# A change to a kernel

A Trainium2 kernel in Tile. Each change is traced through the code before it is run; then its result is given, and at the end why.

## The inputs

From the reference program:

~~~python
D_MODEL = 2048
BATCH = 1
SEQ = 256
DEPTH = 2
N_A = DEPTH // 2
N_B = DEPTH - N_A
M_HEADS = 8
M_QK_DIM = D_MODEL // 2 // M_HEADS
M_V_DIM = D_MODEL // M_HEADS
M_CHUNK = 64
GATE_SOFTCAP = 15.0
M_HQK = M_HEADS * M_QK_DIM
M_HV = M_HEADS * M_V_DIM
M_SPLITS = (M_HQK, 2 * M_HQK, 2 * M_HQK + M_HV, 2 * M_HQK + 2 * M_HV, 2 * M_HQK + 2 * M_HV + M_HEADS)
M_IN_COLS = 2 * M_HQK + 2 * M_HV + 2 * M_HEADS
A_HEADS = 8
A_QK_DIM = D_MODEL // (2 * A_HEADS)
A_V_DIM = 2 * A_QK_DIM
A_HQK = A_HEADS * 2 * A_QK_DIM
A_HV = A_HEADS * A_V_DIM
ROPE_DIM = A_QK_DIM // 4
ROPE_THETA = 500000.0
Q_BLOCK = 128
D_FF = ((8 * D_MODEL // 3 + 255) // 256) * 256
CONV_W = 3
EPS = 1e-6
kernel_name = "yoco_mlstm_diffattn_convffn"
_drawn_inputs = setup_inputs
def setup_inputs(seed: int = 0) -> dict:
    key = jax.random.key(seed)
    ks = jax.random.split(key, 32)
    f32 = jnp.float32
    nrm = lambda k, shape, scale: jax.random.normal(k, shape, f32) * scale
    gain = lambda k, shape: 1.0 + 0.05 * jax.random.normal(k, shape, f32)
    x = jax.random.normal(ks[0], (BATCH, SEQ, D_MODEL), f32)
    offset = jax.random.randint(ks[1], (BATCH, 1), 0, 4096, dtype=jnp.int32)
    positions = offset + jnp.arange(SEQ, dtype=jnp.int32)[None, :]
    fbias = jnp.linspace(3.0, 6.0, M_HEADS, dtype=f32)[None, :] + 0.1 * jax.random.normal(ks[5], (N_A, M_HEADS), f32)
    return {
        "x": x,
        "positions": positions,
        "a_norm": gain(ks[2], (N_A, D_MODEL)),
        "m_w_in": nrm(ks[3], (N_A, D_MODEL, M_IN_COLS), D_MODEL ** -0.5),
        "m_b_igate": nrm(ks[4], (N_A, M_HEADS), 0.1),
        "m_b_fgate": fbias,
        "m_w_hnorm": gain(ks[6], (N_A, M_HEADS, M_V_DIM)),
        "m_w_out": nrm(ks[7], (N_A, M_HV, D_MODEL), M_HV ** -0.5),
        "kv_norm": gain(ks[8], (D_MODEL,)),
        "w_kv": nrm(ks[9], (D_MODEL, A_HQK + A_HV), D_MODEL ** -0.5),
        "b_norm": gain(ks[10], (N_B, D_MODEL)),
        "w_q": nrm(ks[11], (N_B, D_MODEL, A_HQK), D_MODEL ** -0.5),
        "lam_q1": nrm(ks[12], (N_B, A_QK_DIM), 0.1),
        "lam_k1": nrm(ks[13], (N_B, A_QK_DIM), 0.1),
        "lam_q2": nrm(ks[14], (N_B, A_QK_DIM), 0.1),
        "lam_k2": nrm(ks[15], (N_B, A_QK_DIM), 0.1),
        "subln": gain(ks[16], (N_B, A_V_DIM)),
        "w_o": nrm(ks[17], (N_B, A_HV, D_MODEL), A_HV ** -0.5),
        "f_norm": gain(ks[18], (DEPTH, D_MODEL)),
        "w_up": nrm(ks[19], (DEPTH, D_MODEL, 2 * D_FF), D_MODEL ** -0.5),
        "conv_w": nrm(ks[20], (DEPTH, CONV_W, 2 * D_FF), CONV_W ** -0.5),
        "conv_b": nrm(ks[21], (DEPTH, 2 * D_FF), 0.01),
        "w_down": nrm(ks[22], (DEPTH, D_FF, D_MODEL), D_FF ** -0.5),
        "final_norm": gain(ks[23], (D_MODEL,)),
    }
def setup_inputs(seed=0):
    import zlib
    import numpy as np
    out = dict(_drawn_inputs(seed))
    spreads = {}
    factors = {'m_b_igate': 64.0, 'conv_b': 5.132}
    for name, (base, spread) in spreads.items():
        noise = np.random.default_rng([zlib.crc32(name.encode()), seed]).standard_normal(out[name].shape)
        drawn = base * np.exp(spread * noise) if base else spread * noise
        out[name] = __import__('jax').numpy.asarray(drawn.astype(out[name].dtype))
    for name, factor in factors.items():
        out[name] = (out[name] * factor).astype(out[name].dtype)
    return out
~~~

## The kernel

This version passes the check below. Parts that the changes do not touch are left out, as marked.

~~~python
import heapq
import math
from contextlib import ExitStack, contextmanager
import concourse.bass as bass
import concourse.tile as tile
from concourse import mybir
from concourse.masks import make_identity
from concourse._compat import with_exitstack
F32 = mybir.dt.float32
F32R = mybir.dt.float32r
BF16 = mybir.dt.bfloat16
I32 = mybir.dt.int32
AF = mybir.ActivationFunctionType
ALU = mybir.AluOpType
AX = mybir.AxisListType
PSUM = bass.MemoryType.PSUM
P = 128
D = 2048
T = 256
KD = D // P
HEADS = 8
QK = 128
VD = 256
HQK = HEADS * QK
HV = HEADS * VD
AQK = 2 * HEADS * QK
D_FF = 5632
FT = D_FF // P
CAP = 15.0
EPS = 1e-6
SCALE = QK ** -0.5
LAMBDA_INIT = 0.8 - 0.6 * math.exp(-0.3)
NEG = -1e30
G = 512
NG = D // G
RAW = 4
MIXED = (8, 16)
HL = 5
WARM, WARM_X = 28, 24
X_AT = (0, 2, 3, 5, 6, 8, 9)
SQ_AT = (6, 8, 10, 12)
CW = 256
WCOLS = 2048
INV_FREQ = [
    1.0, 0.44036659598350525, 0.1939227432012558, 0.08539710193872452,
    0.03760603070259094, 0.016560440883040428, 0.007292664609849453, 0.0032114461064338684,
    0.0014142135623842478, 0.0006227724370546639, 0.00027424818836152554, 0.00012076973507646471,
    5.3182957344688475e-05, 2.34199997066753e-05, 1.0313385246263351e-05, 4.541670477919979e-06,
]
def two_pi_parts(times):
    left, parts = 2.0 * math.pi * times, []
    for _ in range(2):
        unit = 2.0 ** (math.floor(math.log2(left)) - 10)
        parts.append(math.floor(left / unit) * unit)
        left -= parts[-1]
    return parts + [left]
@with_exitstack
def trunk(
    ctx: ExitStack,
    tc: tile.TileContext,
    freq, x, positions, a_norm, m_w_in, m_b_igate, m_b_fgate, m_w_hnorm, m_w_out,
    kv_norm, w_kv, b_norm, w_q, lam_q1, lam_k1, lam_q2, lam_k2, subln, w_o,
    f_norm, w_up, conv_w, conv_b, w_down, final_norm, out,
):
    nc = tc.nc
    act, dve, pool, pe = nc.scalar, nc.vector, nc.gpsimd, nc.tensor
    const = ctx.enter_context(tc.tile_pool(name="const", bufs=1))
    resid = ctx.enter_context(tc.tile_pool(name="resid", bufs=1))
    big = ctx.enter_context(tc.tile_pool(name="big", bufs=47))
    wpool = ctx.enter_context(tc.tile_pool(name="wpool", bufs=3))
    work = ctx.enter_context(tc.tile_pool(name="work", bufs=2))
    acc_ps = ctx.enter_context(tc.tile_pool(name="acc_ps", bufs=4, space=PSUM))
    sm_ps = ctx.enter_context(tc.tile_pool(name="sm_ps", bufs=4, space=PSUM))
    def block(dt, name, width=T):
        b = big.tile([P, 2 * T + 4], dt, tag="block", name=name)
        return b[:, :width], b[:, width:2 * width], b[:, :2 * width]
    def tmp(name, rows=P, dt=F32):
        return work.tile([rows, T], dt, tag="tmp", name=name, bufs=10)
    def small_ps(name):
        return sm_ps.tile([P, 512], F32, tag="sm", name=name)
    @contextmanager
    def as_written():
        traced = nc.cur_bb.bb.instructions
        before = {i.name for i in traced}
        yield
        last = {}
        for i in traced:
            if i.engine in (act.engine, dve.engine, pe.engine):
                if i.name not in before and i.engine in last:
                    tc.add_manual_dep(i, last[i.engine], mybir.DependencyInfo(mybir.DependencyClass.NoSync, mybir.DependencyReason.DATA), reason="as_written")
                last[i.engine] = i.name
    waiting, clock, loads = [], [0, 0], []
    def later(granules, fn):
        clock[1] += 1
        heapq.heappush(waiting, (clock[0] + granules, clock[1], fn))
    def tick():
        clock[0] += 1
        while waiting and waiting[0][0] <= clock[0]:
            heapq.heappop(waiting)[2]()
    warm, warm_ps = const.tile([P, P], BF16, name="warm"), small_ps("warm_ps")
    dve.memset(warm, 1.0)
    def keep_warm(n):
        for _ in range(n):
            done = pe.matmul(warm_ps[:, :P], warm, warm, start=True, stop=True)
        return done
    keep_warm(WARM)
    tc.keep_in_program_order(act.activation(work.tile([P, 1], F32, name="ahead", bufs=2), warm[:, 0:1], AF.Identity))
    ident = const.tile([P, P], F32, name="ident")
    make_identity(nc, ident)
    ident_r = const.tile([P, P], F32R, name="ident_r")
    dve.tensor_copy(ident_r, ident)
    both_r = const.tile([P, HEADS], F32R, name="both_r")
    dve.tensor_tensor(both_r, ident[:, :HEADS], ident[:, 32:32 + HEADS], op=ALU.add)
    ident_b = const.tile([P, P], BF16, name="ident_b")
    make_identity(nc, ident_b)
    ones = const.tile([P, P], F32, name="ones")
    pool.memset(ones, 1.0)
    half_pi = const.tile([P, 1], F32, name="half_pi")
    pool.memset(half_pi, math.pi / 2)
    mask_a = const.tile([P, 2 * P], BF16, name="mask_a")
    mask_s = const.tile([P, 2 * P], BF16, name="mask_s")
    for m, sign in ((mask_a, 1), (mask_s, -1)):
        pool.memset(m, 0.0)
        m = m.rearrange("p (a c) -> p a c", a=2)
        pool.affine_select(out=m, in_=m, pattern=[[0, 2], [-sign, P]], compare_op=ALU.is_ge, fill=NEG, base=0, channel_multiplier=sign)
    def rows_of(ap):
        return ap.rearrange("(r c) -> r c", c=P)
    def columns(sources, name, dma=None):
        n = sum(s.shape[0] for s in sources)
        cols = const.tile([P, n], F32, name=name)
        at = 0
        for s in sources:
            for r0 in range(0, s.shape[0], P):
                r = min(P, s.shape[0] - r0)
                rows = work.tile([P, P], F32, tag="rows", name="rows")
                (dma or nc.sync).dma_start(rows[:r], s[r0:r0 + r])
                ps = small_ps("cols_ps")
                pe.transpose(ps[:, :r], rows[:r, :], ident[:r, :r])
                dve.tensor_copy(cols[:, at:at + r], ps[:, :r])
                at += r
        return cols
    gain_a = columns([rows_of(a_norm[0])], "gain_a", nc.scalar)
    gate_b = const.tile([40, 1], F32, name="gate_b")
    pool.memset(gate_b, 0.0)
    half_h = const.tile([P, KD], F32, name="half_h")
    sub_g = const.tile([P, 2], F32, name="sub_g")
    ones_row = const.tile([40, T], F32, name="ones_row")
    pool.memset(ones_row, 1.0)
    G_KV, G_B, G_F0, G_F1, G_OUT, G_H, G_SUB, G_LAM = 0, 16, 32, 48, 64, 80, 96, 98
    gains = const.tile([P, 102], F32, name="gains")
    rows = const.tile([P, P], F32, name="rows")
    def parameters_in():
        with tc.issue_after(loads[-1].ins):
            parameter_loads()
    def parameter_loads():
        at = 0
        for a in (rows_of(kv_norm), rows_of(b_norm[0]), rows_of(f_norm[0]), rows_of(f_norm[1]), rows_of(final_norm),
                  rows_of(m_w_hnorm[0].rearrange("h v -> (h v)")), rows_of(subln[0]), lam_q1, lam_k1, lam_q2, lam_k2):
            nc.sync.dma_start(rows[at:at + a.shape[0]], a)
            at += a.shape[0]
    def gate_biases_in():
        with tc.issue_after(loads[-1].ins):
            nc.sync.dma_start(gate_b[0:8], m_b_igate.rearrange("o h -> h o"))
            nc.sync.dma_start(gate_b[32:40], m_b_fgate.rearrange("o h -> h o"))
    def parameters():
        ps = small_ps("cols_ps")
        pe.transpose(ps[:, :102], rows[:102, :], ident[:102, :102])
        dve.tensor_copy(gains, ps[:, :102])
        dve.tensor_scalar(half_h, gains[:, G_H:G_H + KD], 0.5, None, op0=ALU.mult)
        dve.tensor_scalar(sub_g, gains[:, G_SUB:G_SUB + 2], 1.0 - LAMBDA_INIT, None, op0=ALU.mult)
    stream = resid.tile([P, 2, D], F32, name="stream")
    class Norm:
        def __init__(self, gain_cols, name):
            self.cols, self.name = gain_cols, name
            self.r = self.rt = None
            self.kept = {}
            self.sets = [[None] * KD for _ in gain_cols]
            self.parts = work.tile([P, 2, NG], F32, tag="parts", name=f"parts_{name}")
        def squares(self, g):
            for t in range(2):
                act.activation(tmp("sq").bitcast(BF16), stream[:, t, g * G:(g + 1) * G], AF.Square, accum_out=self.parts[:, t, g:g + 1])
        def operands(self, i):
            ps = small_ps("turn_ps")
            for c in range(2):
                for t in range(2):
                    pe.transpose(ps[:, c * T + t * P:c * T + (t + 1) * P], stream[:, t, (i + c) * P:(i + c + 1) * P], ident)
            self.scaled(0, i, ps)
            if len(self.cols) > 1:
                self.kept[i] = block(F32, f"kept{i}")[2]
                act.activation(self.kept[i], ps, AF.Copy)
        def scaled(self, n, i, turned):
            cols, at = self.cols[n]
            for c in range(2):
                self.sets[n][i + c] = scaled_split(turned[:, c * T:(c + 1) * T], cols[:, at + i + c:at + i + c + 1], f"x_{self.name}_{i + c}")
        def second(self, i):
            self.scaled(1, i, self.kept.pop(i))
        def add(self, g):
            self.squares(g)
            for i in range(2):
                later(1, lambda i=i: self.operands(4 * g + 2 * i))
        def rstd(self, after=1):
            with tc.high_priority():
                v = work.tile([P, 2], F32, tag="v2", name="v2")
                dve.tensor_reduce(v, self.parts, axis=AX.X, op=ALU.add)
                dve.tensor_scalar(v, v, 1.0 / D, EPS, op0=ALU.mult, op1=ALU.add)
                self.rt = rsqrt(v, "rt", dve)
            later(after, self.spread)
        def spread(self):
            with tc.high_priority():
                ps = spread(self.rt)
                self.r = work.tile([P, T], F32, tag="rstd", name=f"rstd_{self.name}")
                dve.tensor_copy(self.r, ps[:, :T])
    def rsqrt(v, name, eng):
        i = work.tile([P, 2], I32, tag="rs_i", name="rs_i")
        u = work.tile([P, 2], F32, tag="rs_u", name="rs_u")
        y = work.tile([P, 2], F32, tag=name, name=name, bufs=3)
        dve.tensor_scalar(i, v.bitcast(I32), 1, None, op0=ALU.logical_shift_right)
        dve.tensor_scalar(y.bitcast(I32), i, -1.0, float(0x5F3759DF), op0=ALU.mult, op1=ALU.add)
        for _ in range(3):
            if eng is dve:
                eng.tensor_tensor(u, y, y, op=ALU.mult)
                eng.scalar_tensor_tensor(u, u, -0.5, v, op0=ALU.mult, op1=ALU.mult)
# ... lines 223 to 227 left out
            eng.tensor_tensor(y, y, u, op=ALU.mult)
        return y
    def spread(y):
        h = work.tile([P, 2], F32R, tag="sp_h", name="sp_h")
        l = work.tile([P, 2], F32R, tag="sp_l", name="sp_l")
        dve.tensor_copy(h, y)
        dve.tensor_tensor(l, y, h.bitcast(F32), op=ALU.subtract)
        ps = small_ps("spread_ps")
        for t in range(2):
            cs = slice(t * P, (t + 1) * P)
            pe.matmul(ps[:, cs], h[:, t:t + 1].broadcast_to([P, P]), ident_r, start=True, stop=False)
            pe.matmul(ps[:, cs], l[:, t:t + 1].broadcast_to([P, P]), ident_r, start=False, stop=True)
        return ps
    def split(value, name):
        h, l, hl = block(F32R, name)
        act.activation(h, value, AF.Copy)
        dve.tensor_tensor(l, value, h.bitcast(F32), op=ALU.subtract)
        return h, l, hl
    def scaled_split(ps, scale, name, width=T):
        h, l, hl = block(F32R, name, width)
        act.activation(h[:, :T], ps, AF.Identity, scale=scale)
        dve.scalar_tensor_tensor(l[:, :T], ps, scale, h[:, :T].bitcast(F32), op0=ALU.mult, op1=ALU.subtract)
        return h, l, hl
    spare = {}
    def split_weights(p, h_at, name):
        h, l, _ = block(F32R, f"{name}{h_at}")
        if h_at % 2 == 0:
            spare[name] = block(F32R, f"{name}{h_at}_2")
        hl = spare[name][h_at % 2]
        parts = ((h, l, slice(0, T)), (hl[:, :P], hl[:, P:], slice(T, T + P)))
        for a, _, cs in parts:
            act.activation(a, p[:, cs], AF.Copy)
        for a, b, cs in parts:
            dve.tensor_tensor(b, p[:, cs], a.bitcast(F32), op=ALU.subtract)
        return (h[:, :P], l[:, :P]), (h[:, P:], l[:, P:]), (hl[:, :P], hl[:, P:])
    def weighted(v, p):
        banks = []
        for t in range(2):
            ps = small_ps("val_ps")
            for s in range(t + 1):
                ph, pl = p[t + s]
                vh, vl, _ = v[s]
                for o, (a, b) in enumerate(((ph, vh), (ph, vl), (pl, vh))):
                    pe.matmul(ps[:, :vh.shape[1]], a, b, start=(s == 0 and o == 0), stop=(s == t and o == 2))
            banks.append(ps[:, :vh.shape[1]])
        return banks
    def squares(banks):
        m = work.tile([P, 2], F32, tag="ms", name="ms", bufs=3)
        for t, ps in enumerate(banks):
            act.activation(tmp("sq"), ps[:, :T], AF.Square, accum_out=m[:, t:t + 1])
        return m
    def normed_rows(banks, y, rows):
        for t, ps in enumerate(banks):
            act.activation(rows[t], ps[:, :T], AF.Identity, scale=y[:, t:t + 1])
        return rows
    def turn(rows, name):
        ps = small_ps(name)
        for n in range(2):
            for t in range(2):
                at = n * T + t * P
                pe.transpose(ps[:, at:at + P], rows[t][:, n * P:(n + 1) * P], ident)
        return ps
    def granule(w, c0, cw, k0, kn, raws, j, own=True):
        kc, hc = WCOLS // cw, WCOLS // cw // 2
        at, hc = k0 % kc, min(hc, kn - k0)
        if at == 0:
            raws[j] = wpool.tile([P, kc, cw], F32, tag="raw", name="raw", bufs=RAW)
            n = min(kc, kn - k0)
            loads.append(nc.sync.dma_start(raws[j][:, :n], w[k0 * P:(k0 + n) * P, c0:c0 + cw].rearrange("(k p) n -> p k n", p=P)))
        part = raws[j][:, at:at + hc]
        if not own:
            pairs = [block(F32R, "w2")[:2] for _ in range(hc)]
            for i, (h, l) in enumerate(pairs):
                act.activation(h, part[:, i], AF.Copy)
                dve.tensor_tensor(l, part[:, i], h.bitcast(F32), op=ALU.subtract)
            return pairs
        w2 = wpool.tile([P, WCOLS // cw // 2, 2, cw], F32R, tag="w2", name="w2", bufs=HL)
        act.activation(w2[:, :hc, 0], part, AF.Copy)
        dve.tensor_tensor(w2[:, :hc, 1], part, w2[:, :hc, 0].bitcast(F32), op=ALU.subtract)
        return [(w2[:, i, 0], w2[:, i, 1]) for i in range(hc)]
    def in_order(kn, hc, groups, lead, held=1):
        starts, groups = list(range(0, kn, hc)), list(groups)
        order = [(j, k) for j in groups[:lead] for k in starts[:-held]] + [(j, k) for j in groups[:lead] for k in starts[-held:]]
        return order + [(j, k) for j in groups[lead:] for k in starts], starts[-1]
    def gemm(xs, w, col0, pairs, evac, lead=1, narrow=()):
        kn = len(xs)
        order, last = in_order(kn, 4, pairs, lead)
        raws, accs = {}, {}
        for j, k0 in order:
            if k0 == 0:
                accs[j] = [acc_ps.tile([P, 2 * T], F32, tag="acc", name="acc") for _ in range(2)]
            ps = accs[j]
            halves = granule(w, col0 + j * CW, CW, k0, kn, raws, j)
            wide = j not in narrow
            for i, (wh, wl) in enumerate(halves):
                k = k0 + i
                xh, xl, xhl = xs[k]
                for n in range(2):
# ... lines 326 to 331 left out
                    for o, (a, b, to) in enumerate(ops):
                        pe.matmul(to, a, b, start=(k == 0 and o == 0), stop=(k == kn - 1 and o == len(ops) - 1))
            if k0 == last:
                done = accs.pop(j)
                if wide:
                    for p in done:
                        low = tmp("low")
                        act.activation(low, p[:, T:], AF.Copy)
                        dve.tensor_tensor(p[:, :T], p[:, :T], low, op=ALU.add)
                evac(j, [p[:, :T] for p in done])
            tick()
    def gemm_tokens(xs, w, col0, groups, evac, cw=G, lead=1):
        kn, hc = len(xs), WCOLS // cw // 2
        order, last = in_order(kn, hc, groups, lead, held=4 // hc)
        raws, accs = {}, {}
        for j, k0 in order:
            if k0 == 0:
                accs[j] = [acc_ps.tile([P, 2 * T], F32, tag="acc", name="acc")[:, :cw] for _ in range(2)]
            ps = accs[j]
            for i, (wh, wl) in enumerate(granule(w, col0 + j * cw, cw, k0, kn, raws, j)):
                k = k0 + i
                xh, xl, _ = xs[k]
                for t in range(2):
                    s = slice(t * P, (t + 1) * P)
                    for o, (a, b) in enumerate(((xh, wh), (xl, wh), (xh, wl))):
                        pe.matmul(ps[t], a[:, s], b, start=(k == 0 and o == 0), stop=(k == kn - 1 and o == 2))
            if k0 == last:
                evac(j, accs.pop(j))
            tick()
    def sevenths(w, c0, k0, j, raws):
        raw = wpool.tile([P, 4, G], F32, tag="raw", name="raw", bufs=RAW)
        loads.append(nc.sync.dma_start(raw, w[k0 * P:(k0 + 4) * P, c0:c0 + G].rearrange("(k p) n -> p k n", p=P)))
        b = raw.rearrange("p (a k) (c n) -> p a (k c) n", a=2, c=2)
        d = wpool.tile([P, 2, 4, T], F32, tag="raw", name="diff", bufs=RAW)
        dve.tensor_tensor(d[:, :, 0:2], b[:, :, 0:1].broadcast_to([P, 2, 2, T]), b[:, :, 1:3], op=ALU.subtract)
        dve.tensor_tensor(d[:, :, 2], b[:, :, 2], d[:, :, 0], op=ALU.subtract)
        dve.tensor_tensor(d[:, :, 3], b[:, :, 3], d[:, :, 2], op=ALU.subtract)
        pairs = []
        for a in range(2):
            out = []
            for src in (b[:, a, 1:4], d[:, a]):
                n = src.shape[1]
                w2 = wpool.tile([P, 4, 2, T], F32R, tag="w2", name="w2", bufs=HL)
                act.activation(w2[:, :n, 0], src, AF.Copy)
                dve.tensor_tensor(w2[:, :n, 1], src, w2[:, :n, 0].bitcast(F32), op=ALU.subtract)
                out += [(w2[:, i, 0], w2[:, i, 1]) for i in range(n)]
            pairs.append(out)
        return pairs
    def gemm_sevenths(xs, mixed, w, groups, evac, at):
        kn, raws = len(xs), {}
        last = max(mixed)
        for g in groups:
            a, b = (acc_ps.tile([P, 2 * T], F32, tag="acc", name="acc") for _ in range(2))
            c = d = None
            k0 = 0
            while k0 < kn:
                if k0 in at:
                    if c is None:
                        c, d = small_ps("mix"), small_ps("mix")
                    parts = sevenths(w, g * G, k0, g, raws)
                    for p, (b1, b2, b3, t1, t3, t2, t4) in enumerate(parts):
                        k = k0 + 2 * p
                        first, end = c is not None and k == at[0], k == at[-1] + 2
                        (x0h, x0l, _), (x1h, x1l, _) = xs[k], xs[k + 1]
                        s1, s2, s3, s4 = mixed[k]
                        lo, hi = slice(0, P), slice(P, T)
                        c0, c1 = slice(0, T), slice(T, 2 * T)
                        ops = (((x0h[:, lo], x0l[:, lo]), b1, c[:, c0], first),
                               ((x1h[:, lo], x1l[:, lo]), b3, a[:, c1], False),
                               (s4, b2, a[:, c0], False),
                               (s1, t1, d[:, c0], first),
                               (s3, t3, d[:, c1], False),
                               (s2, t2, c[:, c1], False),
                               ((x1h[:, hi], x1l[:, hi]), t4, b[:, c1], False))
                        for (sh, sl), (th, tl), to, start in ops:
                            for o, (u, v) in enumerate(((sh, th), (sl, th), (sh, tl))):
                                pe.matmul(to, u, v, start=start and o == 0, stop=end and o == 2 and to is not a and to is not b, skip_group_check=True)
                        if p == 0:
                            tick()
                    k0 += 4
                else:
                    for i, (wh, wl) in enumerate(granule(w, g * G, G, k0, kn, raws, g)):
                        xh, xl, _ = xs[k0 + i]
                        for t, ps in enumerate((a, b)):
                            s = slice(t * P, (t + 1) * P)
                            for o, (u, v) in enumerate(((xh, wh), (xl, wh), (xh, wl))):
                                pe.matmul(ps, u[:, s], v, start=(k0 + i == 0 and o == 0), stop=(k0 + i == kn - 1 and o == 2), skip_group_check=True)
                    k0 += 2
                tick()
            evac(g, (a, b), (c, d))
    def gemm_by_tokens(xs, w, col0, evac):
        kn, raws, halves = len(xs), {}, []
        ps = [acc_ps.tile([P, 2 * T], F32, tag="acc", name="acc")[:, :T] for _ in range(2)]
        for t in range(2):
            s = slice(t * P, (t + 1) * P)
            for k in range(kn):
                if t == 0 and k % 4 == 0:
                    halves += granule(w, col0, CW, k, kn, raws, 0, own=k < HL * 4)
                xh, xl, _ = xs[k]
                wh, wl = halves[k]
                for o, (a, b) in enumerate(((xh, wh), (xl, wh), (xh, wl))):
                    pe.matmul(ps[t], a[:, s], b, start=(k == 0 and o == 0), stop=(k == kn - 1 and o == 2))
                if k % 4 == 3 or k == kn - 1:
                    if k == kn - 1:
                        evac(t, ps[t])
                    tick()
    def mixed_in(g, mix):
        c, d = mix
        c0, c1 = slice(g * G, g * G + T), slice(g * G + T, (g + 1) * G)
        u = block(F32, "mixed")
        act.activation(u[0], c[:, T:], AF.Copy)
        dve.tensor_tensor(u[0], c[:, :T], u[0], op=ALU.add)
        dve.tensor_tensor(u[1], d[:, T:], u[0], op=ALU.add)
        dve.tensor_tensor(stream[:, 0, c1], c[:, :T], stream[:, 0, c1], op=ALU.add)
        dve.tensor_tensor(stream[:, 0, c0], stream[:, 0, c0], u[0], op=ALU.add)
        both = stream[:, 1, g * G:(g + 1) * G].rearrange("p (c n) -> p c n", c=2)
        dve.tensor_tensor(both, both, u[1].rearrange("p (o n) -> p o n", o=1).broadcast_to([P, 2, T]), op=ALU.add)
        dve.tensor_tensor(stream[:, :, c0], d[:, :T].rearrange("p (o n) -> p o n", o=1).broadcast_to([P, 2, T]), stream[:, :, c0], op=ALU.add)
    def residual(norm):
        def evac(g, ps, mix=None):
            if mix is not None:
                mixed_in(g, mix)
            for t in range(2):
                rows = stream[:, t, g * G:(g + 1) * G]
                dve.tensor_tensor(rows, ps[t], rows, op=ALU.add)
            if norm is not None:
                norm.add(g)
        return evac
    norm_a = Norm([(gain_a, 0)], "a")
    def first_product(evac):
        xs, w = norm_a.sets[0], m_w_in[0]
        n = HQK // P
        banks = [acc_ps.tile([P, 2 * T], F32, tag="acc", name="acc") for _ in range(n // 2)]
        ps = [banks[j // 2][:, j % 2 * T:(j % 2 + 1) * T] for j in range(n)]
        raw = {}
        def x_in(k):
            nc.sync.dma_start(stream[:, :, k * P:(k + 2) * P], x[0, :, k * P:(k + 2) * P].rearrange("(t p) c -> p t c", p=P))
        def w_in(k, kc, cols=slice(0, HQK)):
            loads.append(nc.sync.dma_start(raw[k][:, k % 2:k % 2 + kc, cols], w[k * P:(k + kc) * P, cols].rearrange("(k p) n -> p k n", p=P)))
        def loads_in(k):
            if k % 2 == 0:
                raw[k] = raw[k + 1] = wpool.tile([P, 2, HQK], F32, tag="raw", name="raw", bufs=RAW)
            if k == 0:
                for c in halves:
                    w_in(k, 1, c)
            elif k < 4:
                w_in(k, 1)
            elif k % 2 == 0:
                w_in(k, 2)
            if k in X_AT:
                x_in(2 + 2 * X_AT.index(k))
        def w_split(k):
            w2[k] = wpool.tile([P, 2, HQK], F32R, tag="w2", name="w2", bufs=HL)
            part = raw[k][:, k % 2]
            for c in (halves if k < 2 else (slice(0, HQK),)):
                act.activation(w2[k][:, 0, c], part[:, c], AF.Copy)
                dve.tensor_tensor(w2[k][:, 1, c], part[:, c], w2[k][:, 0, c].bitcast(F32), op=ALU.subtract)
        def products(k):
            xh, xl, _ = xs[k]
            for j in range(n):
                s = slice(j * P, (j + 1) * P)
                for o, (a, b) in enumerate(((w2[k][:, 0, s], xh), (w2[k][:, 0, s], xl), (w2[k][:, 1, s], xh))):
                    pe.matmul(ps[j], a, b, start=(k == 0 and o == 0 and j % 2 == 0), stop=(k == KD - 1 and o == 2), skip_group_check=True)
        halves, w2 = (slice(0, 512), slice(512, HQK)), {}
        x_in(0)
        for k in range(4):
# ... lines 498 to 519 left out
    def mlstm(norm):
# ... lines 521 to 523 left out
        rows = {}
        def gates():
            gw = wpool.tile([P, WCOLS], F32, tag="raw", name="gw", bufs=RAW)[:, :KD * 16].rearrange("p (k n) -> p k n", n=16)
            gate_w = wpool.tile([P, KD, 104], F32R, tag="w2", name="gate_w", bufs=HL)
            pool.memset(gate_w.bitcast(F32), 0.0)
            nc.sync.dma_start(gw, w[:, 2 * HQK + 2 * HV:].rearrange("(k p) n -> p k n", p=P))
            for a, b in ((0, 0), (8, 32)):
                act.activation(gate_w[:, :, b:b + 8], gw[:, :, a:a + 8], AF.Copy)
                dve.tensor_tensor(gate_w[:, :, 64 + b:72 + b], gw[:, :, a:a + 8], gate_w[:, :, b:b + 8].bitcast(F32), op=ALU.subtract)
            gps = small_ps("gps")
            for k in range(KD):
                pe.matmul(gps[:104], gate_w[:, k], xs[k][2], start=(k == 0), stop=(k == KD - 1))
            (z, e), (s, s2), (lf, c_row), (mx, m_row) = (block(F32, f"gate_{n}")[:2] for n in range(4))
            z, e, s, s2, lf = (a[:40] for a in (z, e, s, s2, lf))
            act.activation(e, gps[:40, T:], AF.Copy)
            act.activation(s, gps[64:104, :T], AF.Copy)
            dve.tensor_tensor(z, gps[:40, :T], e, op=ALU.add)
            dve.tensor_tensor(z, z, s, op=ALU.add)
            dve.tensor_tensor(z, z, norm.r[:40], op=ALU.mult)
            dve.tensor_scalar(z, z, gate_b, 1.0 / CAP, op0=ALU.add, op1=ALU.mult)
            act.activation(z, z, AF.Tanh)
            dve.tensor_scalar(z, z, CAP, None, op0=ALU.mult)
            act.activation(e[f], z[f], AF.Abs)
            act.activation(e[f], e[f], AF.Exp, scale=-1.0)
            dve.tensor_scalar(s[f], e[f], 2.0, None, op0=ALU.add)
            dve.reciprocal(s2[f], s[f])
            dve.tensor_tensor(s[f], e[f], s2[f], op=ALU.mult)
            dve.tensor_tensor(s2[f], s[f], s[f], op=ALU.mult)
            terms = [1.0 / (2 * n + 1) for n in range(9)]
            dve.tensor_scalar(lf[f], s2[f], terms[8], None, op0=ALU.mult)
            for n in range(7, 0, -1):
                dve.scalar_tensor_tensor(lf[f], lf[f], terms[n], s2[f], op0=ALU.add, op1=ALU.mult)
            dve.scalar_tensor_tensor(lf[f], lf[f], 1.0, s[f], op0=ALU.add, op1=ALU.mult)
            dve.tensor_scalar(e[f], z[f], 0.0, None, op0=ALU.min)
            dve.scalar_tensor_tensor(lf[f], lf[f], -2.0, e[f], op0=ALU.mult, op1=ALU.add)
            dve.tensor_tensor_scan(s[f], ones_row[f], lf[f], 0.0, op0=ALU.mult, op1=ALU.add)
            later(5, lambda: running_max(z, s, c_row[:8], mx[:8], m_row[:8]))
        def running_max(z, b, c_row, mx, m_row):
            b_ps = small_ps("b_ps")
            pe.matmul(b_ps[:8, :T], ident[f, 32:40], b[f], start=True, stop=True)
            dve.tensor_tensor(c_row, z[:8], b_ps[:8, :T], op=ALU.subtract)
            dve.tensor_tensor_scan(mx, c_row, c_row, 0.0, op0=ALU.max, op1=ALU.max)
            dve.tensor_tensor(m_row, mx, b_ps[:8, :T], op=ALU.add)
            nm = block(F32R, "nm")[0]
            pool.memset(nm.bitcast(F32), 0.0)
            dve.tensor_scalar(nm[:8], mx, -1.0, None, op0=ALU.mult)
            dve.scalar_tensor_tensor(nm[32:40], mx, -1.0, nm[:8].bitcast(F32), op0=ALU.mult, op1=ALU.subtract)
            rows["nm"] = nm
            later(1, lambda: columns_of(c_row, m_row))
        def columns_of(c_row, m_row):
            ct_ps = small_ps("ct_ps")
            for i, row in enumerate((c_row, m_row)):
                for t in range(2):
                    at = 16 * i + 8 * t
                    pe.transpose(ct_ps[:, at:at + 8], row[:, t * P:(t + 1) * P], ident[:8, :8])
            c_col = work.tile([P, 16], F32, name="c_col", bufs=1)
            e2m = work.tile([P, 2, 8], F32, name="e2m", bufs=1)
            dve.tensor_copy(c_col, ct_ps[:, :16])
            act.activation(e2m, ct_ps[:, 16:32].rearrange("p (t h) -> p t h", t=2), AF.Exp, scale=-2.0)
            rows["c"], rows["e2m"] = c_col, e2m
        q, k, v, hn = ([None] * HEADS for _ in range(4))
        outs = [None] * KD
        def evac_q(ps):
            for j in range(HEADS):
                if j % 2 == 0:
                    q[j:j + 2] = block(F32, f"mq{j // 2}")[:2]
                dve.scalar_tensor_tensor(q[j], ps[j], SCALE, norm.r, op0=ALU.mult, op1=ALU.mult)
        def evac_k(j, ps):
            k[2 * j:2 * j + 2] = block(F32, f"mk{j}")[:2]
            for n in range(2):
                dve.tensor_tensor(k[2 * j + n], ps[n], norm.r, op=ALU.mult)
        def evac_v(g, ps):
            for c in range(2):
                h = 2 * g + c
                v[h] = [scaled_split(ps[t][:, c * VD:(c + 1) * VD], norm.rt[:, t:t + 1], f"mv{h}_{t}", T + 2) for t in range(2)]
                for vh, vl, _ in v[h]:
                    pool.memset(vh[:, T:].bitcast(F32), 1.0)
                    pool.memset(vl[:, T:].bitcast(F32), 0.0)
                later(1 + 4 * c, lambda h=h: weights(h))
        def weights(h):
            wt = block(F32, "wt")[2][:, :384]
            w_ps = small_ps("w_ps")[:, :T]
            pe.matmul(w_ps, both_r[:, h:h + 1].broadcast_to([P, P]), rows["nm"], start=True, stop=True)
            diagonal = wt.rearrange("p (a c) -> p a c", c=P)[:, 0:3:2]
            dve.tensor_tensor(diagonal, w_ps.rearrange("p (a c) -> p a c", a=2), mask_s.rearrange("p (a c) -> p a c", a=2), op=ALU.add)
# ... lines 609 to 618 left out
        def values(h, p):
            banks = weighted(v[h], p)
            m = squares(banks)
            d = work.tile([P, 2], F32, tag="den", name="den", bufs=3)
            for t in range(2):
                dve.tensor_copy(d[:, t:t + 1], banks[t][:, T:T + 1])
            dve.tensor_tensor(d, d, d, op=ALU.mult)
            dve.tensor_tensor(d, d, rows["e2m"][:, :, h], op=ALU.max)
            pool.tensor_scalar(d, d, EPS * VD, None, op0=ALU.mult)
            pool.tensor_tensor(d, d, m, op=ALU.add)
            pool.tensor_scalar(d, d, 1.0 / VD, 1e30, op0=ALU.mult, op1=ALU.min)
            y = rsqrt(d, "yh", pool)
            later(2, lambda: scaled(h, banks, y))
        def scaled(h, banks, y):
            hn[h] = normed_rows(banks, y, block(F32, f"hn{h}")[:2])
        def evac_o(g, ps):
            for c in range(2):
                h, rows = 2 * g + c, []
                for t in range(2):
                    o = tmp("o")
                    act.activation(o, ps[t][:, c * VD:(c + 1) * VD], AF.Tanh, scale=rt_half[:, t:t + 1])
                    dve.scalar_tensor_tensor(o, o, 1.0, hn[h][t], op0=ALU.add, op1=ALU.mult)
                    rows.append(o)
                later(1, lambda h=h, rows=rows: turned(h, rows))
        def turned(h, rows):
            ps = turn(rows, "hn_ps")
            for n in range(2):
                i = 2 * h + n
                outs[i] = scaled_split(ps[:, n * T:(n + 1) * T], half_h[:, i:i + 1], f"mo{i}")
        rt_half = work.tile([P, 2], F32, name="rt_half", bufs=1)
# ... lines 649 to 656 left out
        gemm_tokens(xs, w, 2 * HQK + HV, range(4), evac_o)
        return outs
    def conv_ffn(layer, norm, evac_down, finish=None):
        cw = convs[layer]
        later(2, norm.rstd)
        half = FT // 2
        for part in range(2):
            hidden = [None] * half
            conv_of = {}
            def conv(ps, f):
                u = tmp("u")
                dve.tensor_tensor(u, ps, norm.r, op=ALU.mult)
                c = tmp("c")
                act.activation(c, u, AF.Identity, bias=cw[:, 3, f:f + 1], scale=cw[:, 2, f:f + 1])
                dve.scalar_tensor_tensor(c[:, 1:], u[:, :T - 1], cw[:, 1, f:f + 1], c[:, 1:], op0=ALU.mult, op1=ALU.add)
                dve.scalar_tensor_tensor(c[:, 2:], u[:, :T - 2], cw[:, 0, f:f + 1], c[:, 2:], op0=ALU.mult, op1=ALU.add)
                return c
            def evac_gate(j, ps):
                for n in range(2):
                    c = conv(ps[n], part * half + 2 * j + n)
                    act.activation(c, c, AF.Silu)
                    conv_of[2 * j + n] = c
            mixed = {}
            def evac_val(j, ps):
                pair = []
                for n in range(2):
                    f = 2 * j + n
                    c = conv(ps[n], FT + part * half + f)
                    dve.tensor_tensor(c, c, conv_of[f], op=ALU.mult)
                    hidden[f] = split(c, f"hid{f}")
                    pair.append(c)
                if 4 * (j // 2) in MIXED:
                    mixed[2 * j] = mix(pair)
            def mix(pair):
                (a11, a21), (a12, a22) = ((c[:, :P], c[:, P:]) for c in pair)
                s = block(F32, "sum")[2].rearrange("p (a n) -> p a n", a=4)
                dve.tensor_tensor(s[:, 0], a21, a22, op=ALU.add)
                dve.tensor_tensor(s[:, 1], s[:, 0], a11, op=ALU.subtract)
                dve.tensor_tensor(s[:, 2], a21, a11, op=ALU.subtract)
                dve.tensor_tensor(s[:, 3], a12, s[:, 1], op=ALU.subtract)
                h, l = (block(F32R, "mix")[2].rearrange("p (a n) -> p a n", a=4) for _ in range(2))
                act.activation(h, s, AF.Copy)
                dve.tensor_tensor(l, s, h.bitcast(F32), op=ALU.subtract)
                return [(h[:, i], l[:, i]) for i in range(4)]
# ... lines 701 to 711 left out
    def rotary_tables():
        pos_i = tmp("pos_i", 32, I32)
        nc.sync.dma_start(pos_i, positions.broadcast_to([32, T]))
        fr = const.tile([32, 2], F32, name="fr")
# ... lines 716 to 728 left out
        sin_t = const.tile([32, T], F32, name="sin_t")
        cos_t = const.tile([32, T], F32, name="cos_t")
# ... lines 731 to 735 left out
    def lambda_col():
        pr = const.tile([P, 2], F32, name="pr")
# ... lines 738 to 742 left out
        ex = const.tile([P, 2], F32, name="ex")
        act.activation(ex, ps[:, :2], AF.Exp)
        neg = const.tile([P, 1], F32, name="neg_lam")
# ... lines 746 to 748 left out
    def attention(norm):
# ... lines 750 to 755 left out
            def evac(j, ps):
                pair = block(F32, f"{name}{j}")
                for n in range(2):
                    r = pair[n]
                    dve.tensor_tensor(r, ps[n], norm.r, op=ALU.mult)
                    sw = tmp("sw", 32)
                    dve.stream_shuffle(sw, r[:32], swap)
                    pool.tensor_tensor(sw, sw, sin_t, op=ALU.mult)
                    dve.tensor_tensor(r[:32], r[:32], cos_t, op=ALU.mult)
                    dve.tensor_tensor(r[:32], r[:32], sw, op=ALU.add)
                    dst[2 * j + n] = r
                if then is not None:
                    later(3, lambda: then(j))
            return evac
        def softmax(h):
            nmax = work.tile([P, 4], F32, tag="nmax", name="nmax")
            l = work.tile([P, 4], F32, tag="l", name="l")
# ... lines 773 to 793 left out
        def turned(h, p):
            t_ps = small_ps("t_ps")
            for d, s in ((0, 2), (1, 0), (2, 1)):
                pe.transpose(t_ps[:, d * P:(d + 1) * P], p[:, s * P:(s + 1) * P], ident)
            pt[h] = split_weights(t_ps, h, "pt")
        def evac_v(g, ps):
            for c in range(2):
                h = 2 * g + c
                v = [scaled_split(ps[t][:, c * VD:(c + 1) * VD], norm.rt[:, t:t + 1], f"av{h}_{t}") for t in range(2)]
                later(3 + (4 if g < 3 else 1) * c, lambda h=h, v=v: values(h, v))
        def values(h, v):
            banks = weighted(v, pt[h])
            m = squares(banks)
            pool.tensor_scalar(m, m, 1.0 / VD, EPS, op0=ALU.mult, op1=ALU.add)
            y = rsqrt(m, "yh", pool)
            later(2, lambda: scaled(h, banks, y))
        def scaled(h, banks, y):
            normal = normed_rows(banks, y, [tmp("nrm") for _ in range(2)])
            later(1, lambda: placed(h, normal))
        def placed(h, normal):
            ps = turn(normal, "an_ps")
            for n in range(2):
                outs[2 * h + n] = scaled_split(ps[:, n * T:(n + 1) * T], sub_g[:, n:n + 1], f"ao{2 * h + n}")
        later(2, norm.rstd)
        evac_q = rotated(q, "aq")
        def evac_q_and_operands(j, ps):
            evac_q(j, ps)
            norm.second(2 * j)
# ... lines 822 to 842 left out
    end = work.tile([P, 5, 2], F32, name="end", bufs=1)
    gain_rows, keep = [], {}
    W0, W1 = (NG - 1) * G, D - T
    def gain_cols(c0, width):
        return gain_rows[c0 // G][2][:, c0 % G:c0 % G + width]
    def evac_last(g, ps, mix=None):
        if mix is not None:
            mixed_in(g, mix)
        if g == 0:
            tc.keep_in_program_order(act.activation(work.tile([P, 1], F32, name="ahead", bufs=2), ones[:, 0:1], AF.Sqrt))
# ... lines 853 to 855 left out
        c0, width = g * G, G
# ... lines 857 to 865 left out
    def sums_but_last():
        for t in range(2):
            dve.tensor_reduce(end[:, 1, t:t + 1], norm_out.parts[:, t], axis=AX.X, op=ALU.add)
        dve.tensor_scalar(end[:, 0], end[:, 1], 0.25 / D, 0.25 * EPS, op0=ALU.mult, op1=ALU.add)
    def tokens_done(t, ps):
        base, total, quarter, half, r = (end[:, i, t:t + 1] for i in range(5))
        rows = stream[:, t, W1:]
# ... lines 873 to 880 left out
        dve.scalar_tensor_tensor(rows, rows, r, gain_cols(W1, T), op0=ALU.mult, op1=ALU.mult)
        for eng, c0, c1 in ((act, 0, 768), (dve, 768, W1)):
# ... lines 883 to 886 left out
        for c0, c1 in ((0, 768), (768, D)):
            nc.sync.dma_start(out[0, t * P:(t + 1) * P, c0:c1], stream[:, t, c0:c1])
    def finish(hidden, rows):
        gemm_tokens(hidden, rows[:, W0:], 0, [0], lambda j, ps: evac_last(NG - 1, ps), cw=T)
        gemm_by_tokens(hidden, rows, W1, tokens_done)
    conv_ffn(1, norm_f1, evac_last, finish=finish)
_INS = ['x', 'positions', 'a_norm', 'm_w_in', 'm_b_igate', 'm_b_fgate', 'm_w_hnorm', 'm_w_out',
        'kv_norm', 'w_kv', 'b_norm', 'w_q', 'lam_q1', 'lam_k1', 'lam_q2', 'lam_k2', 'subln', 'w_o',
        'f_norm', 'w_up', 'conv_w', 'conv_b', 'w_down', 'final_norm']
_OUTS = [((1, 256, 2048), 'float32')]
def kernel(**inputs):
# ... lines 898 to 905 left out
    for name, a in [('freq', freq)] + [(n, inputs[n]) for n in _INS]:
        a = _np.ascontiguousarray(a)
        arrays[f"in_{name}_dram"] = a
        args.append(nc.dram_tensor(f"in_{name}_dram", a.shape, _mybir.dt.from_np(a.dtype), kind="ExternalInput").ap())
    for i, (shape, dtype) in enumerate(_OUTS):
        dt = _mybir.dt.from_np(_np.dtype(dtype))
        args.append(nc.dram_tensor(f"out_{i}_dram", shape, dt, kind="ExternalOutput").ap())
# ... lines 913 to 918 left out
~~~

## The check

Each version is built for the chip and then run in the instruction-level simulator with its race detector on. The run must end, and the outputs must be finite and agree with the reference within bounds. A version can fail by a data race, a semaphore race, a deadlock, NaN or inf, wrong values, a read of memory that it has not written, or a refusal by the build. The simulator fills memory that was never written with NaN and refuses most reads of bytes that still belong to an earlier tile. Tile gives a tile its slot at its first write; tiles of one tag take their slots in the order in which the code first writes them, while other ready work may be reordered; a deadlock over slots is found when the kernel is built.

## Change 1, to the kernel above

~~~diff
--- before.py
+++ after.py
@@ -34,7 +34,7 @@
 G = 512
 NG = D // G
 RAW = 4
-MIXED = (8, 16)
+MIXED = (4, 12, 20)
 HL = 5
 WARM, WARM_X = 28, 24
 X_AT = (0, 2, 3, 5, 6, 8, 9)
@@ -358,28 +358,27 @@
             if k0 == last:
                 evac(j, accs.pop(j))
             tick()
-    def sevenths(w, c0, k0, j, raws):
-        raw = wpool.tile([P, 4, G], F32, tag="raw", name="raw", bufs=RAW)
-        loads.append(nc.sync.dma_start(raw, w[k0 * P:(k0 + 4) * P, c0:c0 + G].rearrange("(k p) n -> p k n", p=P)))
-        b = raw.rearrange("p (a k) (c n) -> p a (k c) n", a=2, c=2)
-        d = wpool.tile([P, 2, 4, T], F32, tag="raw", name="diff", bufs=RAW)
-        dve.tensor_tensor(d[:, :, 0:2], b[:, :, 0:1].broadcast_to([P, 2, 2, T]), b[:, :, 1:3], op=ALU.subtract)
+    def sevenths(w, c0, k0, j, raws, n):
+        raw = wpool.tile([P, 4, G], F32, tag="raw", name="raw", bufs=RAW)[:, :2 * n]
+        loads.append(nc.sync.dma_start(raw, w[k0 * P:(k0 + 2 * n) * P, c0:c0 + G].rearrange("(k p) n -> p k n", p=P)))
+        b = raw.rearrange("p (a k) (c n) -> p a (k c) n", a=n, c=2)
+        d = wpool.tile([P, 2, 4, T], F32, tag="raw", name="diff", bufs=RAW)[:, :n]
+        dve.tensor_tensor(d[:, :, 0:2], b[:, :, 0:1].broadcast_to([P, n, 2, T]), b[:, :, 1:3], op=ALU.subtract)
         dve.tensor_tensor(d[:, :, 2], b[:, :, 2], d[:, :, 0], op=ALU.subtract)
         dve.tensor_tensor(d[:, :, 3], b[:, :, 3], d[:, :, 2], op=ALU.subtract)
         pairs = []
-        for a in range(2):
+        for a in range(n):
             out = []
             for src in (b[:, a, 1:4], d[:, a]):
-                n = src.shape[1]
+                m = src.shape[1]
                 w2 = wpool.tile([P, 4, 2, T], F32R, tag="w2", name="w2", bufs=HL)
-                act.activation(w2[:, :n, 0], src, AF.Copy)
-                dve.tensor_tensor(w2[:, :n, 1], src, w2[:, :n, 0].bitcast(F32), op=ALU.subtract)
-                out += [(w2[:, i, 0], w2[:, i, 1]) for i in range(n)]
+                act.activation(w2[:, :m, 0], src, AF.Copy)
+                dve.tensor_tensor(w2[:, :m, 1], src, w2[:, :m, 0].bitcast(F32), op=ALU.subtract)
+                out += [(w2[:, i, 0], w2[:, i, 1]) for i in range(m)]
             pairs.append(out)
         return pairs
     def gemm_sevenths(xs, mixed, w, groups, evac, at):
         kn, raws = len(xs), {}
-        last = max(mixed)
         for g in groups:
             a, b = (acc_ps.tile([P, 2 * T], F32, tag="acc", name="acc") for _ in range(2))
             c = d = None
@@ -388,10 +387,10 @@
                 if k0 in at:
                     if c is None:
                         c, d = small_ps("mix"), small_ps("mix")
-                    parts = sevenths(w, g * G, k0, g, raws)
+                    parts = sevenths(w, g * G, k0, g, raws, min(2, (kn - k0) // 2))
                     for p, (b1, b2, b3, t1, t3, t2, t4) in enumerate(parts):
                         k = k0 + 2 * p
-                        first, end = c is not None and k == at[0], k == at[-1] + 2
+                        first, end = k == at[0], k0 == at[-1] and p == len(parts) - 1
                         (x0h, x0l, _), (x1h, x1l, _) = xs[k], xs[k + 1]
                         s1, s2, s3, s4 = mixed[k]
                         lo, hi = slice(0, P), slice(P, T)
@@ -406,7 +405,7 @@
                         for (sh, sl), (th, tl), to, start in ops:
                             for o, (u, v) in enumerate(((sh, th), (sl, th), (sh, tl))):
                                 pe.matmul(to, u, v, start=start and o == 0, stop=end and o == 2 and to is not a and to is not b, skip_group_check=True)
-                        if p == 0:
+                        if p < len(parts) - 1:
                             tick()
                     k0 += 4
                 else:
~~~

### Trace

**Step 1. The diff, hunk by hunk.**
- `MIXED` goes from `(8, 16)` to `(4, 12, 20)`. It decides for which `j` `evac_val` calls `mix`, so it touches the tag `block` of pool `big` (`bufs=47`).
- `sevenths` gains `n`. The tiles `raw` and `diff` (tag `raw`, `RAW = 4`) are sliced to `2 * n` rows and `n` parts, and the inner width is renamed `m`. Tag `w2` has `HL = 5`.
- `last = max(mixed)` is removed from `gemm_sevenths`.
- The call passes `min(2, (kn - k0) // 2)`. `first` and `end` are rewritten; they set start and stop on PSUM banks `a`, `b`, `c`, `d`.
- The inner `tick()` fires when `p < len(parts) - 1`.

**Step 2. Trips of `gemm_sevenths`.** `FT = 5632 / 128 = 44`, `half = 22`, so `kn = 22`. The call site lies in the omitted part of `conv_ffn`; that `at` is `MIXED` fits `k0 in at` and the old `at[-1] + 2`, but is not printed.
- With `at = (4, 12, 20)`: `k0` = 0 and 2 use `granule`, 4 is mixed, 8 and 10 granule, 12 mixed, 16 and 18 granule, 20 mixed, then 24 ends the loop.
- In `granule`, `kc = 4`, `hc = 2`. Loads occur at 0, 8 and 16, where `k0 % 4 == 0`, and the second halves use the same `raws[j]`. Every `raws` read has its load.
- At `k0 = 20`, `n = min(2, 1) = 1`, so rows 2560 to 2815 of a half with 2816 rows are read. This is in bounds.

**Step 3. Shapes of `sevenths` with n = 1.** `raw` is `[128, 2, 512]`, and `b` becomes `[128, 1, 4, 256]`. The broadcast is `[P, 1, 2, T]`, which matches `d[:, :, 0:2]` of the sliced `diff`. All four rows of `d[:, 0]` are written by the three subtractions before `src = d[:, a]` is read. The unloaded second half of `raw` is never read. The rename to `m` keeps `range(n)` and the slices apart. Nothing is wrong here.

**Step 4. Does `mixed[k]` exist for every part?** `evac_val` stores `mixed[2 * j]` when `4 * (j // 2) in MIXED`. There are 11 pairs, `j` = 0 to 10. Values 4, 12 and 20 are met at `j` = 2, 3, 6, 7 and 10, giving keys 4, 6, 12, 14 and 20. The parts read 4, 6, 12, 14 and 20. No key is missing.

**Step 5. PSUM flags.** The first matmul into `a` and `b` is at `k0 + i == 0` over 512 columns, so their bits are set before the mixed matmuls at `k = 4` add. For `c` and `d`, `first` is true at `k == 4`: the `c0` matmul starts the bank, and the later `c1` matmul finds its bits clear and overwrites. The Trainium skill's PSUM page says `first_mm` clears the whole 2 KiB bank in the written quadrants, and a matmul without it overwrites where the bit is clear, so both halves begin properly.

Question: do `a` and `b` lose their stop, since `k0 + i == kn - 1` is never reached by a granule? The slices `a[:, c0]`, `a[:, c1]` and `b[:, c1]` are new objects, so `to is not a` does not exclude them and they get stop at `k0 = 20`. `b[:, c0]` gets none. The same page says `last_mm` has no observable effect, and the calls carry `skip_group_check=True`. The numbers do not depend on it; whether the builder objects is not printed.

**Step 6. Tags `raw` and `w2`.** One group now writes `raw` tiles 1 + 2 + 1 + 2 + 1 + 2 = 9, against 8 before. At most the two of one `sevenths` call are needed together, beside a prefetch, and each is released by its split. A two-part call makes 4 `w2` tiles of 5, and the one-part call makes 2. All splits precede their matmuls, and the older `w2` readers precede them too, so neither tag closes a cycle.

**Step 7. Tag `block`: what is alive at the last `evac_val` of part 0?** Every `block(...)` takes one of 47 slots, whichever view is used.
- Operands: `scaled` fills `self.sets[n][i + c]` through `scaled_split`, one block for each of `KD = 16`. They are the inputs of the up-projection. Part 1 computes other columns (`part * half + ...`) from the same normalized stream, so they must outlive part 0: 16 slots.
- Hidden: `hidden[f] = split(c, ...)` takes one block for each of 22 tiles, and `gemm_sevenths` reads each in every column group: 22 slots.
- Mixed: `mix` takes one block for `sum`, released after `l` is computed, and two lasting blocks from `block(F32R, "mix")`, also read in every group.

Before the change, `j` = 4, 5, 8, 9 gave 4 × 2 = 8 lasting blocks. 16 + 22 + 8 = 46. When the last `mix` ran at `j` = 9, hidden had reached 20, so the total was below that. The pool fits, with one slot left for `mixed_in`'s block.

After the change, `j` = 2, 3, 6, 7, 10 give 5 × 2 = 10. 16 + 22 + 10 = 48, above 47 even without `sum`.

**Step 8. Running the tight moment.** At `j = 10`, after `split` of hidden 20 and 21: 16 + 22 + 8 (from `j` = 2, 3, 6, 7) = 46. `mix` writes `s`, the 47th. `act.activation(h, s, AF.Copy)` is the first write of `h` and needs a 48th slot.

**Step 9. Can any slot come free first?**
- `s` is released only after `dve.tensor_tensor(l, s, ...)`, which itself needs `h`.
- A hidden or mixed block is released after its reads in the last group. Group 0 must consume `mixed[20]`, whose `h` is the waiting tile. Even if reordered, group 0 cannot end without `h` and `l`, and every group needs them.
- The operand blocks wait for part 1's up-projection, whose own hidden blocks come later in the same tag.

Could the left-out lines 701 to 711 shorten the operands' life? They would have to run part 1's up-projection before part 0's `mix` ended, and that makes up to 22 more hidden blocks. The printed definitions leave no room for it.

So the tile waiting for a slot is needed before any holder can be released, which is a cycle over slots.

**Step 10. Remaining place.** The moved `tick()` with one part runs only the outer `tick()`, so the clock advances once for `k0 = 20`. `later` closures still fire in clock order; no data dependence is lost.

**Step 11. Weighing.** The indices, shapes and products of the change are consistent. The missing stop on `b[:, c0]` is at most a doubt. The slot count of `block`, 48 lasting tiles against `bufs=47`, does not depend on the schedule, and it is met while the kernel is built, in part 0 of the first `conv_ffn`. The forecast is a deadlock over slots reported by the build.

Verdict before the run: it deadlocks (chance of passing: 5 in 100).

### Result

The version deadlocked.

~~~text
DeadlockException: Deadlock detected!
Tile mix_6075 (needed by I-6077, InstActivation from kernel.py::697) is waiting for a slot of tag 'block' of pool 'big' (bufs=47); all of that tag's slots are held by hid0_3921, hid10_4989, hid11_4999, hid12_5199, hid13_5209, hid14_5418, hid15_5428, hid16_5637, hid17_5647, hid18_5847, hid19_5857, hid1_3931, hid20_6057, hid21_6067, hid2_4131, hid3_4141, hid4_4341, hid5_4351, hid6_4560, hid7_4570, hid8_4779, hid9_4789, mix_4359, mix_4360, mix_4578, mix_4579, mix_5217, mix_5218, mix_5436, mix_5437, sum_6070, x_f0_0_3127, x_f0_10_3454, x_f0_11_3457, x_f0_12_3678, x_f0_13_3681, x_f0_14_3689, x_f0_1 [cut]
Tile w2_6624 (needed by I-6625, InstActivation from kernel.py::305) is waiting for a slot of tag 'w2' (without tag= or offset=, a tile's tag is its name) of pool 'wpool' (bufs=5); all of that tag's slots are held by w2_6305, w2_6308, w2_6568, w2_6571, w2_6609.
Tile acc_6605 (needed by I-6612, InstMatmult from kernel.py::417) is waiting for a slot of tag 'acc' (without tag= or offset=, a tile's tag is its name) of pool 'acc_ps' (bufs=4); all of that tag's slots are held by acc_6079, acc_6080, acc_6342, acc_6343.
Tile raw_6733 (needed by I-6734, InstDMACopy from kernel.py::363) is waiting for a slot of tag 'raw' (without tag= or offset=, a tile's tag is its name) of pool 'wpool' (bufs=4); all of that tag's slots are held by diff_6643, raw_6607, raw_6641, raw_6701.
If the tiles on a line above must be live at the same time, raise bufs= for their tag or give some of them another tag.
  line 912, in kernel: with _tile.TileContext(nc, schedule_with_timeline_sim=True) as tc:
~~~

## Trying a fix

Steps 7 to 9 found this: the holders printed before the cut include 22 `hid`, eight `mix` and `sum_6070`; with 16 `x_f0` (likely, the list is cut) that makes 47, so `mix_6075` waits. A repair must supply lasting room outside `block`; one `w2` slot holds both halves.

~~~diff
--- before.py
+++ after.py
@@ -686,6 +686,6 @@
                     pair.append(c)
                 if 4 * (j // 2) in MIXED:
-                    mixed[2 * j] = mix(pair)
-            def mix(pair):
+                    mixed[2 * j] = mix(pair, j == half // 2 - 1)
+            def mix(pair, apart):
                 (a11, a21), (a12, a22) = ((c[:, :P], c[:, P:]) for c in pair)
                 s = block(F32, "sum")[2].rearrange("p (a n) -> p a n", a=4)
@@ -694,5 +694,9 @@
                 dve.tensor_tensor(s[:, 2], a21, a11, op=ALU.subtract)
                 dve.tensor_tensor(s[:, 3], a12, s[:, 1], op=ALU.subtract)
-                h, l = (block(F32R, "mix")[2].rearrange("p (a n) -> p a n", a=4) for _ in range(2))
+                if apart:
+                    both = wpool.tile([P, 2, 4, P], F32R, tag="w2", name="mix_w2", bufs=HL)
+                    h, l = both[:, 0], both[:, 1]
+                else:
+                    h, l = (block(F32R, "mix")[2].rearrange("p (a n) -> p a n", a=4) for _ in range(2))
                 act.activation(h, s, AF.Copy)
                 dve.tensor_tensor(l, s, h.bitcast(F32), op=ALU.subtract)
~~~

At `j = 10` the tag `block` peaks at 16 + 22 + 8 + `sum` = 47, and `mixed_in` later takes the place of `sum`. The 4096-byte tile fits a `w2` slot of 8192 bytes, so no space is added. It leaves four `w2` slots, exactly as many as the `w2` tiles that a two-part `sevenths` call makes. The remaining risks are those exact counts, left-out lines, the missing stop on `b[:, c0]` and rounding. Chance of passing: 85 in 100.

The patched version passed the check.

The pass confirms that the two halves kept at `j = 10` fit a `w2` slot and that 47 `block` slots then suffice; the patched version was not run on a chip. The patch cures the fault and keeps all three entries of `MIXED`. It gives up one `w2` slot from that `mix` until the trip at `k0 = 20` of the last column group. The sentence that a repair must supply room outside `block` is too strict: the build's message also allows a larger `bufs`, and whether the memory has space for that is not printed. That `x_f0` has 16 holders was a guess, marked as likely. The pass does not show the numeric margin.

## Why change 1 failed

The rule comes from the code and the build's message: all tiles of tag `block` share the 47 slots of pool `big`, and a tile that finds none free must wait, so the tiles needed together at one point of the code may not exceed `bufs`. Before the change, `MIXED = (8, 16)` kept 8 `mix` blocks. With 16 operands and 22 hidden tiles that was 46, which left one slot for the block of `mixed_in`.

On a chip. The build stops while the instructions are being ordered, so no program exists and nothing reaches a chip.

The trace in hindsight. Step 7 decided it by adding the lasting blocks to 48, and step 8 placed the stop at the 48th tile.

The claim in steps 7 and 9 that the operands outlive part 0 rested partly on left-out lines of `conv_ffn`; the `x_f0` holders in the message show that operands are still held at that moment. Step 2's `at` as `MIXED` was also unprinted.

Step 5 left open whether the builder objects to `b[:, c0]` having no stop. The patched version leaves those flags as they were and passes, so the check does not object if `at` is `MIXED`, as step 2 took it to be.

To carry over. When a change enlarges a list that decides which loop trips keep tiles, count the lasting tiles of the shared tag at each point where many are alive, such as the last such trip and the uses after it, add the temporaries needed together there, and compare the largest sum with `bufs`.
